# A change to a kernel

A Trainium2 kernel in raw Bass. Each change is traced through the code before it is run; then its result is given, and at the end why.

## The inputs

From the reference program:

~~~python
D_MODEL = 1024
BATCH = 1
SEQ = 512
DEPTH = 1
CHUNK = 64
LEFT_CHUNKS = 8
BAND = (LEFT_CHUNKS + 1) * CHUNK
N_HEADS = 8
HEAD_DIM = 64
D_ATTN = N_HEADS * HEAD_DIM
D_CONV = 512
CONV_K = 31
MAX_REL = 128
D_FF = 2816
FFN_CONV_K = 3
EPS = 1e-6
NEG_INF = -1e30
IN_WIDTHS = (D_ATTN, D_ATTN, D_ATTN, D_CONV, D_CONV, D_MODEL, D_MODEL)
D_IN = D_ATTN * 3 + D_CONV * 2 + D_MODEL * 2
DEPTH_2 = 2
N_MIXERS = 2
PLE_DIM = 256
NEG_BIG = -1e30
A_HEADS = 16
A_KV_HEADS = 4
A_GROUP = A_HEADS // A_KV_HEADS
A_HEAD_DIM = D_MODEL // A_HEADS
A_WIDTH = A_HEADS * A_HEAD_DIM
A_KV_WIDTH = A_KV_HEADS * A_HEAD_DIM
A_IN = A_WIDTH + 2 * A_KV_WIDTH + A_WIDTH
WINDOW = 128
BLOCK = 128
B_HEADS = 16
B_NOPE = 64
B_ROPE = 32
B_VDIM = 64
B_WIDTH = B_HEADS * B_VDIM
Q_LORA = 384
KV_LORA = 256
B_IN = Q_LORA + KV_LORA + B_ROPE + B_WIDTH
ROPE_THETA = 10000.0
Q_BLOCK = 128
N_A = (DEPTH_2 + 1) // 2
N_B = DEPTH_2 // 2
_drawn_inputs = setup_inputs
def setup_inputs(seed=0):
    out = dict(first_inputs(seed))
    for name, value in second_inputs(seed + 1).items():
        if name != "x":
            out[name + "_2"] = value
    return out
def setup_inputs(seed=0):
    import zlib
    import numpy as np
    out = dict(_drawn_inputs(seed))
    spreads = {}
    factors = {'b_ada': 3.992,
     'b_in': 8.0,
     'b_dw_conv': 8.0,
     'b_conv_ln': 8.0,
     'b_conv_o': 8.0,
     'b_dw_ffn': 8.0,
     'norm_g_2': 4.574,
     'a_sink_2': 64.0,
     'b_q_norm_2': 8.0,
     'b_kv_norm_2': 8.0,
     'ple_norm_g_2': 13.875}
    for name, (base, spread) in spreads.items():
        noise = np.random.default_rng([zlib.crc32(name.encode()), seed]).standard_normal(out[name].shape)
        drawn = base * np.exp(spread * noise) if base else spread * noise
        out[name] = __import__('jax').numpy.asarray(drawn.astype(out[name].dtype))
    for name, factor in factors.items():
        out[name] = (out[name] * factor).astype(out[name].dtype)
    return out
~~~

## The kernel

This version passes the check below. Parts that the changes do not touch are left out, as marked.

~~~python
from contextlib import ExitStack
import numpy as np
import concourse.bass as bass
from concourse import mybir
F32 = mybir.dt.float32
F32R = mybir.dt.float32r
ALU = mybir.AluOpType
ACT = mybir.ActivationFunctionType
AX = mybir.AxisListType
P = 128
TOK = 512
D = 1024
KT = D // P
# ... lines 14 to 18 left out
D_CONV = 512
CONV_K = 31
PAD = CONV_K - 1
CT = D_CONV // P
# ... lines 23 to 25 left out
FT = D_FF // P
# ... lines 27 to 35 left out
LOWEST = -3e38
# ... lines 37 to 39 left out
WEIGHT_LEAD = 3
# ... lines 41 to 56 left out
VO = {}
N_VECS = 0
# ... lines 59 to 62 left out
ADA_LATE = [2, 4, 3, 5]
# ... lines 64 to 92 left out
def build(nc, t_x, t_w, t_ada, t_vecs, t_ident, t_rope, t_rope_k, t_rel, t_alibi, t_sink, t_p, out):
    with ExitStack() as ctx:
# ... lines 95 to 97 left out
        def sem(name):
            return ctx.enter_context(nc.semaphore(name))
# ... lines 100 to 102 left out
        a_hi = nc.alloc_sbuf_tensor_at("a_hi", [P, KT, TOK], F32R, offset=a_at)
        a_lo = nc.alloc_sbuf_tensor_at("a_lo", [P, KT, TOK], F32R, offset=a_at + 4 * KT * TOK)
# ... lines 105 to 107 left out
        vecs = sb("vecs", [P, N_VECS])
        ident = sb("ident", [P, P])
        ones = sb("ones", [P, P])
        rope = sb("rope", [P, TOK])
        sink = sb("sink", [P, 2, A_HEADS])
        mod = sb("mod", [P, 6 * KT])
        gvec = sb("gvec", [P, 4 * KT])
        c_act = sb("c_act", [P, 2 * KT])
        rs = sb("rs", [P, 3, TOK])
        sq = sb("sq", [P, 2, TOK])
        tmp = sb("tmp", [P, 2, TOK])
# ... lines 119 to 123 left out
        def at(name, kib, shape, dt=F32):
            size = 4 * int(np.prod(shape[1:]))
            assert kib * 1024 + size <= arena_kib * 1024, name
            return nc.alloc_sbuf_tensor_at(name, shape, dt, offset=slab_at + int(kib * 1024))
        qk_hi, qk_lo = at("qk_hi", 0, [P, 8, TOK], F32R), at("qk_lo", 16, [P, 8, TOK], F32R)
        v_hi, v_lo = at("v_hi", 32, [P, NT, D_ATTN], F32R), at("v_lo", 40, [P, NT, D_ATTN], F32R)
        c_acc = at("c_acc", 48, [P, CT, TOK])
        u_pad = at("u_pad", 56, [P, CT, PAD + TOK])
        rel = at("rel", 65, [P, 2, TOK])
# ... lines 133 to 147 stand in the diff
        c_gate = at("c_gate", 97, [P, TOK])
        c_val, gel = sq[:, 1, :], sq[:, 0, :]
        y_d = at("y_d", 0, [P, KT, TOK])
# ... lines 151 to 177 left out
        kr_r = at("kr_r", 88, [P, TOK])
        ps = ctx.enter_context(nc.psum_tensor("ps", [P, 8, TOK], F32))
        consts_in, x_in, rel_in, sink_in = sem("consts_in"), sem("x_in"), [sem(f"rel_in{i}") for i in range(2)], sem("sink_in")
# ... lines 181 to 187 stand in the diff
        sq_ready, sq_used, stat_free, rs_ready = sem("sq_ready"), sem("sq_used"), sem("stat_free"), sem("rs_ready")
        tmp_w, hi_done = sem("tmp_w"), sem("hi_done")
        lin_done = sem("lin_done")
        dve_step, act_step, conv_step = sem("dve_step"), sem("act_step"), sem("conv_step")
        s_done, s_free, m_ready, e_done = sem("s_done"), sem("s_free"), sem("m_ready"), sem("e_done")
        v_half, r_ready, p_ready, p_ready_act, t_done, pt_hi_done, pt_ready = sem("v_half"), sem("r_ready"), sem("p_ready"), sem("p_ready_act"), sem("t_done"), sem("pt_hi_done"), sem("pt_ready")
        rel_ready = sem("rel_ready")
        h_ready = {n: sem("ready_" + n) for n in (
            "h1", "glu_sig", "glu", "conv", "cs", "rope_k", "qk", "v", "o1_half", "o1", "ln_mean", "cv", "gate_sig", "gate_a", "y", "y_f", "x_mix", "h2",
# ... lines 197 to 199 left out
        R = h_ready
        v_step = sem("v_step")
        def v(name, i=0, n=1):
            return vecs[:, VO[name] + i:VO[name] + i + n]
# ... lines 204 to 210 left out
        for f in range(CT):
            evicted.append((R["glu"], f + 1))
# ... lines 213 to 262 left out
        attn1 = Attn(H1, 0, half, lambda h: (qk_hi[half(h), h // 2, :], qk_lo[half(h), h // 2, :]),
# ... lines 264 to 305 left out
        def _(sp):
# ... lines 307 to 317 left out
            for k in range(KT):
                sp.wait_ge(R["fin"], k + 1)
                sp.dma_start(out[:, k, :], x[:, k, :]).then_inc(out_done, 16)
# ... lines 321 to 338 stand in the diff
                if h >= 2:
                    pool.wait_ge(m_ready, NT * (h - 1))
# ... lines 341 to 355 stand in the diff
                if layer == 0:
                    pool.wait_ge(R["x_ffn"], KT)
                    pool.dma_start(rope_k[:, :], t_rope_k).then_inc(R["rope_k"], 16)
# ... lines 359 to 362 left out
                else:
                    for g in range(16):
                        pool.wait_ge(R["q_t"], g + 1)
                        pool.tensor_tensor(q3_f[64:96, :], q3_f[64:96, :], q3_r[64:96, :], ALU.add).then_inc(R["q_r"], 1)
# ... lines 367 to 369 left out
        def _(pe):
# ... lines 371 to 385 left out
            def tiles(name, n, src, ready=None, base=0, kt=KT, per=1, between=None):
                for f in range(n):
                    o = free_bank(LT[name] + f)
                    w = weights(CH[name] + f // per)
                    for k in range(kt):
                        if ready is not None:
                            pe.wait_ge(ready, base + k + 1)
# ... lines 393 to 414 left out
            def square_sum(k, n):
# ... lines 416 to 419 left out
                pe.matmul(ps[:, STAT_BANK, :], ones[:, :], sq[:, q % 2, :], start=(k == 0), stop=(k == n - 1)).then_inc(sq_used, 1)
                squares[0] += 1
            def behind(f):
# ... lines 423 to 429 stand in the diff
                    m = pe.matmul(ps[:, MOD_BANK, j:j + 1], acc[:, P * j:P * j + P], ones[:, 0:1], start=True, stop=True)
                m.then_inc(mod_sum, 1)
            def scores(a, h, t):
# ... lines 433 to 440 left out
            def turn(a, h, t):
# ... lines 442 to 451 left out
                for s in range(b, e):
                    m = pe.transpose(ps[:, T_BANK + n % 2, P * s:P * s + P], a.p[:, n % 4, a.p_at + P * (s - b):a.p_at + P * (s - b) + P], ident[:, :])
# ... lines 454 to 467 left out
            def attention(a, before=None, after=None):
                pe.wait_ge(stat_free, events[0])
                for i in range(NT * a.heads + NT + (a in attn3)):
                    h, t = divmod(i, NT)
                    if h < a.heads:
                        if t == 0 and before is not None:
                            before(h)
                        scores(a, h, t)
                    if 0 <= i - 3 < NT * a.heads:
                        turn(a, *divmod(i - 3, NT))
                    if t % 2 == 1 and h >= 1 and a not in attn3:
                        values(a, h - 1, t // 2)
                    if after is not None:
                        after(h, t)
            A, B = (a_hi, a_lo), (b_hi, b_lo)
            pe.wait_ge(ones_set, 1)
            for k in range(KT):
                square_sum(k, KT)
            mod_group(0, acc_a[:, 0, :])
            mod_group(1, acc_a[:, 1, :])
            tiles("glu", 8, A, R["h1"])
            tiles("qk", 8, A)
            token_tiles(LT["v"], CH["v"], 4, A, D_ATTN, KT, 0)
            pe.wait_ge(R["qk"], 8)
# ... lines 492 to 498 stand in the diff
                    m.then_inc(R["ln_sum"], 1)
                if f == 11:
                    pe.wait_ge(R["ln_mean"], CT)
                    for k in range(CT):
                        square_sum(k, CT)
            tiles("gates", 2 * KT, A, between=conv_norm)
            pe.wait_ge(R["qk"], 8)
            pe.wait_ge(R["v"], NT)
# ... lines 507 to 512 stand in the diff
                    o = free_bank(LT["ac"] + 2 * f + j)
                    for k in range(CT):
                        if j:
# ... lines 516 to 523 stand in the diff
                    mod_group(4 + f // 4, acc_b)
            tiles("mix", KT, (y_hi, y_lo), R["y"], between=behind_mix)
            square_sum(KT - 1, KT)
            for k in range(KT):
                square_sum(k, KT)
            with pe.Fori(0, FT // 2) as i:
                for j in range(4):
# ... lines 531 to 534 left out
                    for k in range(KT):
                        if j == 0:
                            pe.wait_ge(R["h2"], k + 1)
                        m = mm3(ps[:, tile % LIN, :], cols(w, P * k), (a_hi[:, k, :], a_lo[:, k, :]), k == 0, k == KT - 1)
# ... lines 539 to 541 left out
            def down(k, n, slot, start, stop, ready):
                pe.wait_ge(w_lo_done, n)
                pe.wait_ge(R["g"], ready)
                w = w_hi[:, slot, :], w_lo[:, slot, :]
# ... lines 546 to 597 left out
            for hf in range(2):
# ... lines 599 to 624 left out
                keys(0)
                queries(0)
                queries(1)
                attention(a, before, after)
# ... lines 629 to 635 stand in the diff
                act.wait_ge(w_land[n % RAW], 16 * (n // RAW + 1))
                if n >= SLOTS:
                    act.wait_ge(*used_at[n - SLOTS])
                act.activation(w_hi[:, n % SLOTS, :], w_raw[:, n % RAW, :], ACT.Copy).then_inc(w_hi_done, 1)
            def hi_of_tmp(dst, n=None):
                act.wait_ge(tmp_w, tmps[0] + 1)
                act.activation(dst, tmp[:, tmps[0] % 2, :] if n is None else tmp[:, tmps[0] % 2, 0:n], ACT.Copy).then_inc(hi_done, 1)
                tmps[0] += 1
            def square(src, s, val):
                if s is not None:
                    act.wait_ge(s, val)
                q = sqs[0]
                if q >= 2:
                    act.wait_ge(sq_used, q - 1)
                act.activation(sq[:, q % 2, :], src, ACT.Square).then_inc(sq_ready, 1)
                sqs[0] += 1
            def rsqrt(n):
                act.wait_ge(sq_used, sqs[0])
                act.activation(rs[:, rss[0] % 3, :], ps[:, STAT_BANK, :], ACT.Ln, bias=EPS, scale=1.0 / n).then_inc(stat_free, 1)
                evs[0] += 1
                act.wait_ge(stat_free, evs[0])
                act.activation(rs[:, rss[0] % 3, :], rs[:, rss[0] % 3, :], ACT.Exp, scale=-0.5).then_inc(rs_ready, 1)
                rss[0] += 1
# ... lines 659 to 674 left out
            def norms(a, n):
# ... lines 676 to 680 left out
                act.activation(p, p, ACT.Copy, scale=col[:, 2, n % 4:n % 4 + 1]).then_inc(p_ready_act, 1)
            def turn_hi(a, h, t):
# ... lines 683 to 689 left out
                act.activation(a.pt[0][:, b:e, P * t:P * t + P],
                               ps[:, T_BANK + n % 2, P * b:P * e].rearrange("p (s q) -> p s q", q=P), ACT.Copy).then_inc(pt_hi_done, 1)
            def attention(a, outs, after=None, first=None):
                late = int(a in attn3)
                for i in range(NT * a.heads + NT + 2 + late):
                    h, t = divmod(i, NT)
                    if first is not None:
                        first(h, t)
                    if 0 <= i - 3 < NT * a.heads:
                        turn_hi(a, *divmod(i - 3, NT))
                    if h < a.heads:
                        exps(a, h, t)
                    if 0 <= i - 1 < NT * a.heads:
                        norms(a, a.n0 + i - 1)
                    if after is not None:
                        after(h, t)
                    if t == 1 + late and h >= 3 and h % 2 == 1:
# ... lines 707 to 719 stand in the diff
                tmps[0] += 1
            for f in range(CT):
                for j in range(2):
                    split(CH["glu"] + 2 * f + j + WEIGHT_LEAD)
                act.wait_ge(lin_done, LT["glu"] + 2 * f + 2)
                if f:
# ... lines 726 to 736 stand in the diff
            for j in range(2 * KT):
                split(CH["gates"] + j + WEIGHT_LEAD)
                act.wait_ge(lin_done, LT["gates"] + j + 1)
# ... lines 740 to 745 stand in the diff
                    rsqrt(D_CONV)
                if j == 13:
                    for k in range(CT):
# ... lines 749 to 751 left out
                        act.activation(sq[:, k % 2, :], c_acc[:, k, :], ACT.Sigmoid, bias=v("b_ln", k),
                                       scale=v("g_ln", k)).then_inc(R["cn_sig"], 1)
            act.wait_ge(R["gate_sig"], 2 * KT)
# ... lines 755 to 761 stand in the diff
                split(CH["ac"] + f + WEIGHT_LEAD)
                hi_of_tmp(y_hi[:, f, :])
            for k in range(KT):
                split(CH["mix"] + k + WEIGHT_LEAD)
                square(y_f[:, k, :], R["y_f"], k + 1)
            rsqrt(D)
            for k in range(KT):
                square(x[:, k, :], R["x_mix"], k + 1)
            rsqrt(D)
            act.wait_ge(gains, 4)
            for k in range(KT):
                act.wait_ge(tmp_w, tmps[0] + 1)
                act.activation(a_hi[:, k, :], tmp[:, tmps[0] % 2, :], ACT.Identity,
                               bias=mod[:, 3 * KT + k:3 * KT + k + 1]).then_inc(hi_done, 1)
                tmps[0] += 1
# ... lines 777 to 779 left out
            t0 = tmps[0]
            with act.Fori(0, FT // 2) as i:
                for pair in range(2):
                    for j in range(2):
# ... lines 784 to 787 left out
                        act.activation(w_hi[:, n % SLOTS, :], w_raw[:, n % RAW, :], ACT.Copy).then_inc(w_hi_done, 1)
                    act.wait_ge(tmp_w, i * 2 + (t0 + pair))
                    for j, (c, s, b_at, w_at) in enumerate(((c_val, R["u_val"], 0, 0), (c_gate[:, :], R["u_gate"], FT, FT))):
                        bank = (LT["up"] + 2 * pair + j) % LIN
                        act.wait_ge(lin_done, i * 4 + (LT["up"] + 2 * pair + j + 1))
                        act.activation(c, ps[:, bank, :], ACT.Identity,
                                       bias=vecs[:, bass.ds(i * 2 + (VO["b_dwf"] + b_at + pair), 1)],
                                       scale=vecs[:, bass.ds(i * 2 + (VO["w_dwf"] + 2 * 2 * FT + w_at + pair), 1)])
                        act.activation(u_ff[:, 2 * pair + j, U0:U0 + TOK], ps[:, bank, :], ACT.Copy).then_inc(s, 1)
                    act.wait_ge(R["cf_gate"], i * 4 + (2 * pair + 2))
                    act.activation(gel, c_gate[:, :], ACT.Gelu_apprx_tanh).then_inc(R["gel"], 1)
                    act.wait_ge(tmp_w, i * 2 + (t0 + pair + 1))
                    act.activation(g_hi.rearrange("p k n -> p (k n)")[:, bass.ds(i * (2 * TOK) + pair * TOK, TOK)],
                                   tmp[:, (t0 + pair) % 2, :], ACT.Copy).then_inc(hi_done, 1)
# ... lines 802 to 804 left out
            with act.Fori(0, (FT - 6) // 4) as i:
                for j in range(4):
# ... lines 807 to 809 left out
                    act.activation(w_hi[:, n % SLOTS, :], w_raw[:, n % RAW, :], ACT.Copy).then_inc(w_hi_done, 1)
# ... lines 811 to 815 left out
            def scaled_input(hi, gain, k, s, val):
                square(x[:, k, :], s, val)
                act.activation(hi[:, k, :], x[:, k, :], ACT.Identity, scale=v(gain, k)).then_inc(hi_done, 1)
# ... lines 819 to 827 left out
            for f in range(KT):
# ... lines 829 to 832 left out
                act.activation(zs[:, :], z2[:, f, :], ACT.Sigmoid).then_inc(R["z_sig"], 1)
# ... lines 834 to 869 left out
            for b in range(2):
                act.activation(k3_hi[64:96, b, :], kr_f[64:96, :], ACT.Copy).then_inc(hi_done, 1)
            for k in range(QT + KVT):
                hi_of_tmp(cq_hi[:, k, :] if k < QT else ck_hi[:, k - QT, :])
            for f in range(KT):
# ... lines 875 to 878 left out
                act.activation(zs3[:, :], z3[:, f, :], ACT.Sigmoid).then_inc(R["z_sigb"], 1)
            for hf in range(2):
                a = attn3[hf]
                split(CH[f"b_v{hf}"] + WEIGHT_LEAD)
                for t in range(NT):
                    act.wait_ge(lin_done, LT[f"b_v{hf}"] + t + 1)
                    act.activation(vb_hi[:, t, :], ps[:, (LT[f"b_v{hf}"] + t) % LIN, :], ACT.Copy).then_inc(hi_done, 1)
                def key_hi(h):
# ... lines 887 to 892 left out
                    act.activation(k3_hi[0:64, h % 2, :], src, ACT.Copy).then_inc(hi_done, 1)
                def query_hi(h):
# ... lines 895 to 897 left out
                    act.activation(q3_hi[0:96, h % 2, :], q3_f[0:96, :], ACT.Copy).then_inc(hi_done, 1)
# ... lines 899 to 915 left out
        def _(dve):
            tmps, his, lin, steps, taps, units, rss, evs = [0], [0], [0], [0], [0], [0], [0], [0]
            def split(n):
                if n >= N_CHUNKS:
                    return
                dve.wait_ge(w_hi_done, n + 1)
                dve.tensor_tensor(w_lo[:, n % SLOTS, :], w_raw[:, n % RAW, :], w_hi[:, n % SLOTS, :].bitcast(F32),
                                  ALU.subtract).then_inc(w_lo_done, 1)
            def step(ins):
                steps[0] += 1
                ins.then_inc(dve_step, 1)
                dve.wait_ge(dve_step, steps[0])
            def lo(dst, src, hi, ready):
                his[0] += 1
                dve.wait_ge(hi_done, his[0])
                return dve.tensor_tensor(dst, src, hi.bitcast(F32), ALU.subtract).then_inc(ready, 1)
            def tmp_slot():
                tmps[0] += 1
                return tmp[:, (tmps[0] - 1) % 2, :]
            def lo_of_tmp(dst, hi, ready, n=TOK):
                lo(dst, tmp[:, (tmps[0] - 1) % 2, 0:n], hi, ready)
# ... lines 937 to 939 left out
            def wait_rs():
                rss[0] += 1
                dve.wait_ge(rs_ready, rss[0])
                return rs[:, (rss[0] - 1) % 3, :]
# ... lines 944 to 957 stand in the diff
                    dve.scalar_tensor_tensor(acc, src, c_act[:, k:k + 1], acc, ALU.mult, ALU.add).then_inc(ada_used, 1)
            def mod_group(g):
                grp = (1, 0, *ADA_LATE)[g]
                dve.wait_ge(mod_sum, g + 1)
                dve.tensor_tensor(mod[:, KT * grp:KT * grp + KT], ps[:, MOD_BANK, 0:KT], v("b_ada", KT * grp, KT),
                                  ALU.add).then_inc(mod_ready, 1)
            def gain(i, name, grp, add):
                dve.scalar_tensor_tensor(gvec[:, KT * i:KT * i + KT], mod[:, KT * grp:KT * grp + KT], add, v(name, 0, KT),
                                         ALU.add, ALU.mult).then_inc(gains, 1)
# ... lines 967 to 981 stand in the diff
                b, e = a.spans[t]
                w, c = P * (e - b), n % 4
                s = ps[:, S_BANK + n % 2, 0:w]
# ... lines 985 to 988 left out
                if a is attn1:
# ... lines 990 to 993 left out
                    bias, least, dst = rel[:, h % 2, TOK - w:TOK], -LOWEST, p1[:, c, 0:w]
                else:
# ... lines 996 to 999 left out
                    bias, least, dst = alibi[:, h % 2, off:off + w], sink[:, 1, g:g + 1], minus_s[:, n % 2, 1:1 + w]
# ... lines 1001 to 1004 left out
                dve.tensor_tensor_reduce(dst, s, bias, -1.0, least, ALU.add, ALU.min, col[:, 0, c:c + 1]).then_inc(m_ready, 1)
# ... lines 1006 to 1009 left out
            def norms(a, n):
# ... lines 1011 to 1015 left out
                dve.tensor_scalar(p, p, col[:, 2, n % 4:n % 4 + 1], None, ALU.mult).then_inc(p_ready, 1)
            def turn_lo(a, h, t):
# ... lines 1018 to 1020 left out
                dve.tensor_tensor(a.pt[1][:, b:e, P * t:P * t + P],
                                  ps[:, T_BANK + n % 2, P * b:P * e].rearrange("p (s q) -> p s q", q=P),
                                  a.pt[0][:, b:e, P * t:P * t + P].bitcast(F32), ALU.subtract).then_inc(pt_ready, 1)
            def attention(a, outs, after=None, first=None):
                half_out, pair_lo = outs
                last = NT * a.heads
                late = int(a in attn3)
                for i in range(last + NT + 3 + late):
                    h, t = divmod(i, NT)
                    if first is not None:
                        first(h, t)
                    if h < a.heads:
                        maxima(a, h, t)
                    if 0 <= i - 1 < last:
                        inverse(a, a.n0 + i - 1)
                    if 0 <= i - 3 < last:
                        turn_lo(a, *divmod(i - 3, NT))
                    if 0 <= i - 1 < last:
                        norms(a, a.n0 + i - 1)
                    if t == late and 2 <= h < a.heads + 2:
                        half_out(h - 2)
                    if after is not None:
                        after(h, t)
                    if t == 2 + late and h >= 3 and h % 2 == 1:
                        pair_lo(h - 2)
            def outs_of(a, op, hi, lo_, half_sem, ready, base=0):
                def half_out(h):
                    rows = half(h)
                    m = op(h, rows, tmp[rows, tmps[0] % 2, :], bank(a.lin(h))[rows, :])
                    if h % 2 == 0:
                        m.then_inc(half_sem, 1)
                    else:
                        m.then_inc(tmp_w, 1)
                        tmps[0] += 1
# ... lines 1055 to 1067 stand in the diff
            mod_group(1)
# ... lines 1069 to 1083 stand in the diff
                    split(CH["glu"] + 2 * f + j + WEIGHT_LEAD)
                src = bank(LT["glu"] + 2 * f)
                dve.wait_ge(R["glu_sig"], f + 1)
                dve.scalar_tensor_tensor(u_pad[:, f, PAD:PAD + TOK], src, v("b_in", BI_GA + f), sig[:, :], ALU.add,
                                         ALU.mult).then_inc(R["glu"], 1)
            dve.wait_ge(R["glu"], CT)
            for f in range(8):
                split(CH["qk"] + f + WEIGHT_LEAD)
                src = bank(LT["qk"] + f)
# ... lines 1093 to 1099 stand in the diff
                conv_taps(5)
            for t in range(NT):
                lo(v_lo[:, t, :], bank(LT["v"] + t), v_hi[:, t, :], R["v"])
            def out1(h, rows, dst, src):
                return dve.tensor_scalar(dst, src, vecs[rows, VO["b_in"] + BI_V + h // 2:VO["b_in"] + BI_V + h // 2 + 1], None, ALU.add)
# ... lines 1105 to 1111 stand in the diff
                        dve.scalar_tensor_tensor(c_acc[:, k, :], ps[:, STAT_BANK, :], -1.0 / D_CONV, c_acc[:, k, :], ALU.mult,
                                                 ALU.add).then_inc(R["ln_mean"], 1)
                if j == 13:
                    r = wait_rs()
                    for k in range(CT):
                        dve.tensor_tensor(c_acc[:, k, :], c_acc[:, k, :], r, ALU.mult).then_inc(R["cn"], 1)
                    for k in range(CT):
                        dve.wait_ge(R["cn_sig"], k + 1)
                        dve.tensor_scalar(c_acc[:, k, :], c_acc[:, k, :], v("g_ln", k), v("b_ln", k), ALU.mult, ALU.add).then_inc(R["cn"], 1)
                        dve.wait_ge(R["cn"], CT + k + 1)
                        dve.tensor_tensor(c_acc[:, k, :], c_acc[:, k, :], sq[:, k % 2, :], ALU.mult).then_inc(R["cs"], 1)
# ... lines 1123 to 1133 stand in the diff
                slot = tmp_slot()
# ... lines 1135 to 1142 stand in the diff
                mod_unit()
                dve.tensor_copy(y_f[:, k, :], bank(LT["mix"] + k)).then_inc(R["y_f"], 1)
                if k % 4 == 3:
                    mod_group(4 + k // 4)
# ... lines 1147 to 1150 left out
            def residual(y, order, i, ready):
                r = wait_rs()
                dve.wait_ge(gains, 4)
                before = steps[0]
                for k in range(KT + 1):
                    if k < KT:
                        dve.scalar_tensor_tensor(y[:, k, :], y[:, k, :], gvec[:, KT * i + k:KT * i + k + 1], r, ALU.mult,
                                                 ALU.mult).then_inc(dve_step, 1)
                    if k:
                        dve.wait_ge(dve_step, before + k)
                        dve.tensor_tensor(x[:, k - 1, :], x[:, k - 1, :], y[:, k - 1, :], ALU.add).then_inc(ready, 1)
                steps[0] += KT
            dve.wait_ge(R["y_f"], KT)
# ... lines 1164 to 1171 stand in the diff
                    for j in range(2):
                        n = CH["up"] + 2 * pair + j + WEIGHT_LEAD
                        dve.wait_ge(w_hi_done, i * 4 + (n + 1))
                        dve.tensor_tensor(w_lo[:, n % SLOTS, :], w_raw[:, n % RAW, :], w_hi[:, n % SLOTS, :].bitcast(F32),
                                          ALU.subtract).then_inc(w_lo_done, 1)
                    for tap in (1, 0):
                        for j, (c, s, u_s, w_at) in enumerate(((c_val, R["cf_val"], R["u_val"], 0), (c_gate[:, :], R["cf_gate"], R["u_gate"], FT))):
# ... lines 1179 to 1182 left out
                            dve.scalar_tensor_tensor(c, u_ff[:, 2 * pair + j, tap:tap + TOK],
                                                     vecs[:, bass.ds(i * 2 + (VO["w_dwf"] + tap * 2 * FT + w_at + pair), 1)],
                                                     c, ALU.mult, ALU.add).then_inc(s, 1)
                    dve.wait_ge(R["gel"], i * 2 + (pair + 1))
                    dve.wait_ge(R["cf_val"], i * 4 + (2 * pair + 2))
                    slot = (t0 + pair) % 2
                    dve.tensor_tensor(tmp[:, slot, :], gel, c_val, ALU.mult).then_inc(tmp_w, 1)
                    dve.wait_ge(hi_done, i * 2 + (h0 + pair + 1))
                    at_k = bass.ds(i * (2 * TOK) + pair * TOK, TOK)
                    dve.tensor_tensor(g_lo.rearrange("p k n -> p (k n)")[:, at_k], tmp[:, slot, :],
                                      g_hi.rearrange("p k n -> p (k n)")[:, at_k].bitcast(F32), ALU.subtract).then_inc(R["g"], 1)
            tmps[0] += FT
            his[0] += FT
            for k in range(3):
                split(CH["down"] + k + WEIGHT_LEAD)
            with dve.Fori(0, (FT - 6) // 4) as i:
                for j in range(4):
                    n = CH["down"] + 3 + j + WEIGHT_LEAD
                    dve.wait_ge(w_hi_done, i * 4 + (n + 1))
                    dve.tensor_tensor(w_lo[:, n % SLOTS, :], w_raw[:, n % RAW, :], w_hi[:, n % SLOTS, :].bitcast(F32),
                                      ALU.subtract).then_inc(w_lo_done, 1)
# ... lines 1204 to 1209 left out
            def scaled_lo(lo_, hi, gain_, k, s, val, ready):
                his[0] += 1
                dve.wait_ge(s, val)
                dve.wait_ge(hi_done, his[0])
                dve.scalar_tensor_tensor(lo_[:, k, :], x[:, k, :], v(gain_, k), hi[:, k, :].bitcast(F32), ALU.mult,
                                         ALU.subtract).then_inc(ready, 1)
# ... lines 1216 to 1219 left out
            for f in range(KT):
                split(CH["a_q"] + f + WEIGHT_LEAD)
                src = bank(LT["a_q"] + f)
                slot = tmp_slot()
                dve.scalar_tensor_tensor(slot, src, HD ** -0.5, r, ALU.mult, ALU.mult).then_inc(tmp_w, 1)
                lo_of_tmp(b_lo[:, f, :], b_hi[:, f, :], R["q_a"])
            for f in range(2):
                split(CH["a_k"] + f + WEIGHT_LEAD)
                src = bank(LT["a_k"] + f)
                slot = tmp_slot()
                dve.tensor_tensor(slot, src, r, ALU.mult).then_inc(tmp_w, 1)
                lo_of_tmp(ka_lo[:, f, :], ka_hi[:, f, :], R["k_a"])
            def silu_tiles(name, z, sg, t_sem, sig_sem, ready):
                for f in range(KT):
                    split(CH[name] + f + WEIGHT_LEAD)
                    dve.tensor_tensor(z[:, f, :], bank(LT[name] + f), r, ALU.mult).then_inc(t_sem, 1)
                    dve.wait_ge(t_sem, f + 1)
                    dve.wait_ge(sig_sem, f + 1)
                    dve.tensor_tensor(z[:, f, :], z[:, f, :], sg[:, :], ALU.mult).then_inc(ready, 1)
# ... lines 1239 to 1244 left out
            for t in range(NT):
                src = bank(LT["a_v"] + t)
                slot = tmp_slot()
                dve.tensor_scalar(slot[:, 0:256], src[:, 0:256], rcol[:, t:t + 1], None, ALU.mult).then_inc(tmp_w, 1)
                lo_of_tmp(va_lo[:, t, :], va_hi[:, t, :], R["v_a"], 256)
            dve.wait_ge(sink_in, 16)
            dve.tensor_scalar(sink[:, 1, :], sink[:, 0, :], -1.0, None, ALU.mult).then_inc(R["z_a"], 1)
# ... lines 1252 to 1295 left out
            for part, (n0_, n_, name, hi, lo_) in enumerate(((0, QT, "q_norm", cq_hi, cq_lo), (QT, KVT, "kv_norm", ck_hi, ck_lo))):
                r2 = wait_rs()
                for k in range(n_):
                    slot = tmp_slot()
# ... lines 1300 to 1404 left out
def _constants():
# ... lines 1406 to 1408 left out
    rope = np.ones((P, TOK), np.float32)
# ... lines 1410 to 1414 left out
    return np.eye(P, dtype=np.float32), rope * np.float32((B_NOPE + B_ROPE) ** -0.5), rope, alibi
def kernel(**inputs):
# ... lines 1417 to 1419 left out
    ident, rope, rope_k, alibi = _constants()
# ... lines 1421 to 1447 left out
~~~

## The check

Each version is built for the chip and then run in the instruction-level simulator with its race detector on. The run must end, and the outputs must be finite and agree with the reference within bounds. A version can fail by a data race, a semaphore race, a deadlock, NaN or inf, wrong values, a read of memory that it has not written, or a refusal by the build. The simulator fills memory that was never written with NaN and refuses most reads of bytes that still belong to an earlier tile.

## Change 1, to the kernel above

~~~diff
--- before.py
+++ after.py
@@ -133,15 +133,17 @@
         p1 = at("p1", 69, [P, 4, TOK])
         pt1_hi, pt1_lo = at("pt1_hi", 77, [P, NT, TOK], F32R), at("pt1_lo", 85, [P, NT, TOK], F32R)
         ada_a = at("ada_a", 69, [P, 6, D])
-        ada_b = at("ada_b", 92, [P, 2, D])
+        ada_b = [at(f"ada_b{i}", kib, [P, D]) for i, kib in enumerate((92, 8, 12, 28, 96, 48))]
+        ada_p = at("ada_p", 96, [P, D])
         acc_a = at("acc_a", 48, [P, 2, D])
         acc_b = at("acc_b", 56, [P, D])
+        acc_p = at("acc_p", 60, [P, D])
         sig = at("sig", 93, [P, TOK])
         cv_hi, cv_lo = at("cv_hi", 32, [P, CT, TOK], F32R), at("cv_lo", 40, [P, CT, TOK], F32R)
         gate_t = at("gate_t", 77, [P, KT, TOK])
         gprod = at("gprod", 24, [P, 2, TOK])
         y_hi, y_lo = at("y_hi", 60, [P, KT, TOK], F32R), at("y_lo", 76, [P, KT, TOK], F32R)
-        y_f = at("y_f", 0, [P, KT, TOK])
+        y_f = at("y_f", 32, [P, KT, TOK])
         g_hi, g_lo = at("g_hi", 0, [P, FT, TOK], F32R), at("g_lo", 44, [P, FT, TOK], F32R)
         U0 = FFN_K - 1
         u_ff = at("u_ff", 88, [P, 4, U0 + TOK])
@@ -181,7 +183,9 @@
         alibi_in, p_in, out_done = [sem(f"alibi_in{i}") for i in range(2)], sem("p_in"), sem("out_done")
         w_land = [sem(f"w_land{i}") for i in range(RAW)]
         w_hi_done, w_lo_done, down_step = sem("w_hi_done"), sem("w_lo_done"), sem("down_step")
-        ada_land = [sem(f"ada_land{i}") for i in range(8)]
+        ada_land = [sem(f"ada_land{i}") for i in range(12)]
+        ada_p_land, ada_p_used, vecs_in, conv_step_p = sem("ada_p_land"), sem("ada_p_used"), sem("vecs_in"), sem("conv_step_p")
+        ada_p_prod, conv_prod = sem("ada_p_prod"), sem("conv_prod")
         ada_used = sem("ada_used")
         sig_c, c_ready, mod_sum, mod_ready, gains = sem("sig_c"), sem("c_ready"), sem("mod_sum"), sem("mod_ready"), sem("gains")
         ones_set, margins = sem("ones_set"), sem("margins")
@@ -321,18 +325,25 @@
             sp.wait_ge(out_done, 16 * KT)
         @block.gpsimd
         def _(pool):
-            pool.dma_start(vecs[:, :], t_vecs).then_inc(consts_in, 16)
-            pool.dma_start(x[:, :, :], t_x).then_inc(x_in, 16)
-            pool.dma_start(ident[:, :], t_ident).then_inc(consts_in, 16)
-            pool.dma_start(rope[:, :], t_rope).then_inc(consts_in, 16)
-            pool.memset(ones[:, :], 1.0).then_inc(ones_set, 1)
+            pool.dma_start(vecs[:, :], t_vecs).then_inc(vecs_in, 16)
             for u in range(16):
+                if u == 4:
+                    pool.dma_start(x[:, :, :], t_x).then_inc(x_in, 16)
+                    pool.memset(ones[:, :], 1.0).then_inc(ones_set, 1)
                 if u >= 6:
                     pool.wait_ge(ada_used, u - 5)
                 pool.dma_start(ada_a[:, u % 6, :], t_ada[(1, 0)[u // 8], u % 8]).then_inc(ada_land[u % 6], 16)
+            pool.dma_start(ident[:, :], t_ident).then_inc(consts_in, 16)
+            pool.dma_start(rope[:, :], t_rope).then_inc(consts_in, 16)
             pool.dma_start(sink[:, 0, :], t_sink.to_broadcast([P, A_HEADS])).then_inc(sink_in, 16)
             pool.wait_ge(mod_ready, 2)
             pool.memset(u_pad[:, :, 0:PAD], 0.0).then_inc(margins, 1)
+            pool.dma_start(ada_p[:, :], t_ada[ADA_LATE[0], 0]).then_inc(ada_p_land, 16)
+            for k in range(1, CONV_K):
+                pool.wait_ge(conv_prod, k + 1)
+                if k > 1:
+                    pool.wait_ge(conv_step_p, k - 1)
+                pool.tensor_tensor(c_acc[:, CT - 1, :], c_acc[:, CT - 1, :], sq[:, k % 2, :], ALU.add).then_inc(conv_step_p, 1)
             for h in range(H1):
                 if h == 0:
                     pool.wait_ge(R["qk"], 8)
@@ -341,15 +352,24 @@
                 pool.dma_start(rel[:, h % 2, :], t_rel[h]).then_inc(rel_in[h % 2], 16)
                 pool.wait_ge(rel_in[h % 2], 16 * (h // 2 + 1))
                 pool.memset(rel[0:CHUNK, h % 2, TOK - CHUNK:TOK], MASKED).then_inc(rel_ready, 1)
-            for u in range(32):
-                if u < 2:
+                pool.wait_ge(ada_p_prod, h + 1)
+                if h:
+                    pool.tensor_tensor(acc_p[:, :], acc_p[:, :], ada_p[:, :], ALU.add).then_inc(ada_p_used, 1)
+                    pool.wait_ge(ada_p_used, h)
+                if h + 1 < KT:
+                    pool.dma_start(ada_p[:, :], t_ada[ADA_LATE[0], h + 1]).then_inc(ada_p_land, 16)
+            n_late = len(ada_b)
+            for u in range(24):
+                if u == 0:
                     pool.wait_ge(lin_done, LT["o1"] + H1)
-                else:
-                    pool.wait_ge(ada_used, 16 + u - 1)
-                pool.dma_start(ada_b[:, u % 2, :], t_ada[ADA_LATE[u // 8], u % 8]).then_inc(ada_land[6 + u % 2], 16)
+                if u == 5:
+                    pool.wait_ge(R["cv"], CT)
+                if u >= n_late:
+                    pool.wait_ge(ada_used, 16 + u - n_late + 1)
+                pool.dma_start(ada_b[u % n_late][:, :], t_ada[ADA_LATE[1 + u // 8], u % 8]).then_inc(ada_land[6 + u % n_late], 16)
             pool.wait_ge(R["y"], KT)
             pool.dma_start(x[:, :, :], t_x).then_inc(x_in, 16)
-            pool.wait_ge(ada_used, 48)
+            pool.wait_ge(ada_used, 40)
             pool.wait_ge(R["y_f"], KT)
             pool.memset(u_ff[:, :, 0:U0], 0.0).then_inc(margins, 1)
             for layer in range(2):
@@ -423,7 +443,10 @@
                 if f:
                     square_sum(f - 1, KT)
             def mod_group(g, acc):
-                pe.wait_ge(ada_used, 8 * (g + 1))
+                if g == 2:
+                    pe.wait_ge(ada_p_used, KT - 1)
+                else:
+                    pe.wait_ge(ada_used, KT * (g + (g < 2)))
                 if g:
                     pe.wait_ge(mod_ready, g)
                 for j in range(KT):
@@ -492,7 +515,8 @@
             pe.wait_ge(R["v"], NT)
             def conv_norm(f):
                 if f == 9:
-                    pe.wait_ge(conv_step, CONV_K * CT)
+                    pe.wait_ge(conv_step, CONV_K * (CT - 1))
+                    pe.wait_ge(conv_step_p, CONV_K - 1)
                     pe.wait_ge(stat_free, events[0])
                     for k in range(CT):
                         m = pe.matmul(ps[:, STAT_BANK, :], ones[:, :], c_acc[:, k, :], start=(k == 0), stop=(k == CT - 1))
@@ -507,6 +531,7 @@
             attention(attn1)
             pe.wait_ge(pt_ready, n1)
             pe.wait_ge(R["o1"], H1 // 2)
+            mod_group(2, acc_p)
             for f in range(KT):
                 w = weights(CH["ac"] + f)
                 for j, src in enumerate(((qk_hi, qk_lo), (cv_hi, cv_lo))):
@@ -516,8 +541,7 @@
                             pe.wait_ge(R["cv"], k + 1)
                         m = mm3(o, cols(w, P * (CT * j + k)), (src[0][:, k, :], src[1][:, k, :]), k == 0, k == CT - 1)
                     m.then_inc(lin_done, 1)
-                if f % 4 == 3:
-                    mod_group(2 + f // 4, acc_b)
+            mod_group(3, acc_b)
             def behind_mix(f):
                 behind(f)
                 if f % 4 == 3:
@@ -629,7 +653,7 @@
             rest("b", A, B, R["o3"])
         @block.scalar
         def _(act):
-            tmps, his, sqs, rss, steps, evs = [0], [0], [0], [0], [0], [0]
+            tmps, sqs, rss, evs, prods = [0], [0], [0], [0], [0]
             def split(n):
                 if n >= N_CHUNKS:
                     return
@@ -707,13 +731,14 @@
                         outs(h // 2 - 1)
             def outs_of(bufs):
                 return lambda i: hi_of_tmp(bufs[:, i, :])
-            for n in range(WEIGHT_LEAD):
+            act.wait_ge(vecs_in, 16)
+            act.activation(c_act[:, KT:2 * KT], v("c", 0, KT), ACT.Sigmoid).then_inc(sig_c, 1)
+            for n in range(WEIGHT_LEAD - 1):
                 split(n)
-            act.wait_ge(consts_in, 48)
-            act.activation(c_act[:, KT:2 * KT], v("c", 0, KT), ACT.Sigmoid).then_inc(sig_c, 1)
             for k in range(KT):
                 square(x[:, k, :], x_in, 16)
             rsqrt(D)
+            split(WEIGHT_LEAD - 1)
             for k in range(KT):
                 act.wait_ge(tmp_w, tmps[0] + 1)
                 act.activation(a_hi[:, k, :], tmp[:, tmps[0] % 2, :], ACT.Identity, bias=mod[:, k:k + 1]).then_inc(hi_done, 1)
@@ -726,11 +751,24 @@
                     act.wait_ge(R["glu"], f)
                 act.activation(sig[:, :], ps[:, (LT["glu"] + 2 * f + 1) % LIN, :], ACT.Sigmoid,
                                bias=v("b_in", BI_GB + f)).then_inc(R["glu_sig"], 1)
+            def conv_products(n):
+                for k in range(prods[0], min(prods[0] + n, CONV_K)):
+                    src, w = u_pad[:, CT - 1, k:k + TOK], v("w_dw", k * CT + CT - 1)
+                    if k == 0:
+                        act.wait_ge(R["glu"], CT)
+                        act.activation(c_acc[:, CT - 1, :], src, ACT.Identity, bias=v("b_dw", CT - 1), scale=w).then_inc(conv_prod, 1)
+                    else:
+                        if k > 2:
+                            act.wait_ge(conv_step_p, k - 2)
+                        act.activation(sq[:, k % 2, :], src, ACT.Copy, scale=w).then_inc(conv_prod, 1)
+                    prods[0] = k + 1
             for f in range(8):
                 split(CH["qk"] + f + WEIGHT_LEAD)
                 hi_of_tmp(qk_hi[:, f, :])
+                conv_products(2)
             for j in range(4):
                 split(CH["v"] + j + WEIGHT_LEAD)
+                conv_products(2)
             for t in range(NT):
                 act.wait_ge(lin_done, LT["v"] + t + 1)
                 act.activation(v_hi[:, t, :], ps[:, (LT["v"] + t) % LIN, :], ACT.Copy).then_inc(hi_done, 1)
@@ -740,6 +778,7 @@
                 dst = x[:, j, :] if j < KT else gate_t[:, j - KT, :]
                 act.activation(dst, ps[:, (LT["gates"] + j) % LIN, :], ACT.Sigmoid,
                                bias=v("b_in", BI_A + j)).then_inc(R["gate_sig"], 1)
+                conv_products(2)
                 if j == 11:
                     for k in range(CT):
                         square(c_acc[:, k, :], R["ln_mean"], k + 1)
@@ -755,7 +794,12 @@
             for k in range(KT):
                 act.activation(gate_b[:, k, :], gate_t[:, k, :], ACT.Copy).then_inc(R["gate_sig"], 1)
             act.wait_ge(R["gate_sig"], 3 * KT)
-            attention(attn1, outs_of(qk_hi))
+            def ada_product(h, t):
+                if t == 2 and h < KT:
+                    act.wait_ge(ada_p_land, 16 * (h + 1))
+                    act.activation(ada_p[:, :] if h else acc_p[:, :], ada_p[:, :], ACT.Copy,
+                                   scale=c_act[:, h:h + 1]).then_inc(ada_p_prod, 1)
+            attention(attn1, outs_of(qk_hi), ada_product)
             for k in range(CT):
                 act.activation(cv_hi[:, k, :], c_acc[:, k, :], ACT.Copy).then_inc(hi_done, 1)
             for f in range(KT):
@@ -944,14 +988,15 @@
             def mod_unit():
                 u = units[0]
                 units[0] += 1
-                slot, turn = (u % 6, u // 6) if u < 16 else (6 + u % 2, (u - 16) // 2)
-                src = ada_a[:, u % 6, :] if u < 16 else ada_b[:, u % 2, :]
+                late = u - 16
+                slot, turn = (u % 6, u // 6) if late < 0 else (6 + late % len(ada_b), late // len(ada_b))
+                src = ada_a[:, u % 6, :] if late < 0 else ada_b[late % len(ada_b)][:, :]
                 acc = acc_a[:, u // 8, :] if u < 16 else acc_b[:, :]
                 dve.wait_ge(ada_land[slot], 16 * (turn + 1))
                 k = u % 8
                 if k == 0:
                     if u >= 24:
-                        dve.wait_ge(mod_sum, u // 8)
+                        dve.wait_ge(mod_sum, u // 8 + 1)
                     dve.tensor_scalar(acc, src, c_act[:, 0:1], None, ALU.mult).then_inc(ada_used, 1)
                 else:
                     dve.wait_ge(ada_used, u)
@@ -967,15 +1012,15 @@
             def conv_taps(n):
                 for _ in range(n):
                     i = taps[0]
-                    if i == CONV_K * CT:
+                    if i == CONV_K * (CT - 1):
                         return
                     taps[0] += 1
-                    k, f = divmod(i, CT)
+                    k, f = divmod(i, CT - 1)
                     src, w = u_pad[:, f, k:k + TOK], v("w_dw", k * CT + f)
                     if k == 0:
                         dve.tensor_scalar(c_acc[:, f, :], src, w, v("b_dw", f), ALU.mult, ALU.add).then_inc(conv_step, 1)
                     else:
-                        dve.wait_ge(conv_step, i - CT + 1)
+                        dve.wait_ge(conv_step, i - CT + 2)
                         dve.scalar_tensor_tensor(c_acc[:, f, :], src, w, c_acc[:, f, :], ALU.mult, ALU.add).then_inc(conv_step, 1)
             def maxima(a, h, t):
                 n = a.n0 + NT * h + t
@@ -1055,13 +1100,13 @@
                 def pair_lo(h):
                     lo_of_tmp(lo_[:, base + h // 2, :], hi[:, base + h // 2, :], ready)
                 return half_out, pair_lo
-            for n in range(WEIGHT_LEAD):
-                split(n)
-            dve.wait_ge(consts_in, 48)
+            dve.wait_ge(vecs_in, 16)
             dve.wait_ge(sig_c, 1)
             step(dve.tensor_tensor(c_act[:, 0:KT], v("c", 0, KT), c_act[:, KT:2 * KT], ALU.mult))
             for u in range(16):
                 mod_unit()
+                if u in (0, 2, 15):
+                    split((0, 2, 15).index(u))
             mod_group(0)
             dve.wait_ge(mod_ready, 1)
             gain(0, "g_pre_mix", 1, 1.0)
@@ -1069,15 +1114,21 @@
             r = wait_rs()
             dve.wait_ge(gains, 1)
             dve.wait_ge(mod_ready, 2)
-            def modulated(k, r, i, grp, ready):
-                slot = tmp_slot()
-                dve.scalar_tensor_tensor(slot, x[:, k, :], gvec[:, KT * i + k:KT * i + k + 1], r, ALU.mult, ALU.mult).then_inc(tmp_w, 1)
-                his[0] += 1
-                dve.wait_ge(hi_done, his[0])
-                dve.scalar_tensor_tensor(a_lo[:, k, :], slot, mod[:, KT * grp + k:KT * grp + k + 1], a_hi[:, k, :].bitcast(F32),
-                                         ALU.add, ALU.subtract).then_inc(ready, 1)
-            for k in range(KT):
-                modulated(k, r, 0, 0, R["h1"])
+            def modulated(r, i, grp, ready):
+                for k in range(KT + 1):
+                    if 2 <= k < KT:
+                        dve.wait_ge(ready, k - 1)
+                    if k < KT:
+                        dve.scalar_tensor_tensor(tmp_slot(), x[:, k, :], gvec[:, KT * i + k:KT * i + k + 1], r, ALU.mult,
+                                                 ALU.mult).then_inc(tmp_w, 1)
+                    if k:
+                        his[0] += 1
+                        dve.wait_ge(hi_done, his[0])
+                        dve.scalar_tensor_tensor(a_lo[:, k - 1, :], tmp[:, (tmps[0] - (2 if k < KT else 1)) % 2, :],
+                                                 mod[:, KT * grp + k - 1:KT * grp + k], a_hi[:, k - 1, :].bitcast(F32),
+                                                 ALU.add, ALU.subtract).then_inc(ready, 1)
+            modulated(r, 0, 0, R["h1"])
+            dve.wait_ge(consts_in, 32)
             dve.wait_ge(margins, 1)
             for f in range(CT):
                 for j in range(2):
@@ -1093,7 +1144,7 @@
                 slot = tmp_slot()
                 scale = HD ** -0.5 if f < 4 else 1.0
                 dve.tensor_scalar(slot, src, v("b_in", f), scale, ALU.add, ALU.mult).then_inc(tmp_w, 1)
-                conv_taps(5)
+                conv_taps(4)
                 lo_of_tmp(qk_lo[:, f, :], qk_hi[:, f, :], R["qk"])
             for j in range(4):
                 split(CH["v"] + j + WEIGHT_LEAD)
@@ -1105,7 +1156,7 @@
             for j in range(2 * KT):
                 split(CH["gates"] + j + WEIGHT_LEAD)
                 if j < 10:
-                    conv_taps(7)
+                    conv_taps(5)
                 if j == 10:
                     dve.wait_ge(R["ln_sum"], 1)
                     for k in range(CT):
@@ -1123,11 +1174,11 @@
             attention(attn1, outs_of(attn1, out1, qk_hi, qk_lo, R["o1_half"], R["o1"]))
             for k in range(CT):
                 lo(cv_lo[:, k, :], c_acc[:, k, :], cv_hi[:, k, :], R["cv"])
+            mod_group(2)
             for f in range(KT):
                 split(CH["ac"] + f + WEIGHT_LEAD)
                 t0 = LT["ac"] + 2 * f
                 dve.tensor_tensor(gprod[:, 0, :], bank(t0), x[:, f, :], ALU.mult).then_inc(R["gate_a"], 1)
-                mod_unit()
                 dve.scalar_tensor_tensor(gprod[:, 1, :], bank(t0 + 1), v("b_conv_o", f), gate_b[:, f, :], ALU.add,
                                          ALU.mult).then_inc(R["gate_a"], 1)
                 mod_unit()
@@ -1135,8 +1186,7 @@
                 dve.wait_ge(R["gate_a"], 2 * f + 2)
                 dve.tensor_tensor(slot, gprod[:, 0, :], gprod[:, 1, :], ALU.add).then_inc(tmp_w, 1)
                 lo_of_tmp(y_lo[:, f, :], y_hi[:, f, :], R["y"])
-                if f % 4 == 3:
-                    mod_group(2 + f // 4)
+            mod_group(3)
             for k in range(KT):
                 split(CH["mix"] + k + WEIGHT_LEAD)
                 mod_unit()
@@ -1164,8 +1214,7 @@
             dve.wait_ge(x_in, 32)
             residual(y_f, range(KT), 1, R["x_mix"])
             r = wait_rs()
-            for k in range(KT):
-                modulated(k, r, 2, 3, R["h2"])
+            modulated(r, 2, 3, R["h2"])
             t0, h0 = tmps[0], his[0]
             with dve.Fori(0, FT // 2) as i:
                 for pair in range(2):
~~~

### Trace

1. Hunks in order.
 - Layout: `ada_b` becomes six 4 KiB slots at 92, 8, 12, 28, 96, 48. `ada_p` goes to 96, `acc_p` to 60, `y_f` from 0 to 32.
 - Semaphores: `ada_land` grows to 12; six new names appear.
 - Pool: `vecs` uses `vecs_in`; x moves to u == 4; ident and rope come after the 16 loads. A loop adds conv channel tile 3, the `rel` loop accumulates `acc_p`, and the late loop has 24 units.
 - PE: new `mod_group` waits, conv wait split in two, groups 2 and 3 moved.
 - ACT: order at the start, `conv_products`, `ada_product`.
 - DVE: `mod_unit` slots, three conv tiles, pipelined `modulated`, groups 2 and 3 moved, one `mod_unit` fewer per ac tile.

2. Slot bytes. `qk_hi` is 0..16 KiB, `qk_lo` 16..32. The attention output replaces indices 0..3, so 0..8 and 16..24 stay live for the ac matmuls. Slots 8..16 and 28..32 hold the K half, whose last reader is the scores of head 7. Pool waits `lin_done, LT["o1"] + H1` and TensorE matmuls complete in program order, so those reads are over. `gprod` is 24..28, disjoint. Slot 5, 48..52, is `c_acc` 0 and 1; `if u == 5: pool.wait_ge(R["cv"], CT)` follows both the `cv_hi` and `cv_lo` reads. Slot 4 equals `ada_p`, and Pool itself waited `ada_p_used, 7` before it.

3. `y_f` at 32..48 covers `cv_hi` and `cv_lo`. Its first write follows `bank(LT["mix"])`, a matmul issued after all ac matmuls on PE, so they are complete. `y_hi` is 60..76, `y_lo` 76..92, `ada_b` 5 ends at 52: nothing touches 32..48. `g_hi` (0..44) and `g_lo` (44..88) are written only after the residual has read `y_f`.

4. `u_pad` takes 4*542*4 = 8672 bytes, 56..64.47. `acc_p` at 60..64 lies on its tiles 1 to 3. Could ACT write `acc_p` at h=0 while DVE taps still read? ACT passed `R["ln_mean"]` at j == 11. DVE gives that after `ln_sum`, which PE gives after `conv_step` 93 and `conv_step_p` 30. All tap reads precede it. `y_hi` tile 0 lands on `acc_p`, but its ac matmuls follow PE's `mod_group(2, acc_p)`.

5. Late unit counts. DVE makes 16 early units, 8 in ac and 16 in mix (one `mod_unit()` in front of a second printed one): 40, as in `pool.wait_ge(ada_used, 40)`. Load u ≥ 6 waits `16 + u - 6 + 1`, that is unit 16+(u-6) finished, the slot's last reader. u=6 waits 17; u=23 waits 34. Landing: late=6 gives slot 6, turn 1, wait 32; late=23 gives slot 11, turn 3, wait 64. One DMA is in flight per semaphore.

6. Groups. PE waits g=0: 8, g=1: 16, g=3: 24, g=4: 32, g=5: 40. At mix f=3 the DVE has made 24+8 = 32 units. Unit 24 waits `mod_sum` 4 and unit 32 waits 5, so `acc_b` is not overwritten before its sum. `ADA_LATE[0]` = 2 matches `grp` at g=2; `1 + u // 8` gives 4, 3, 5 for g=3, 4, 5.

7. PSUM for the earlier `mod_group(2)`: could the bank hold attention data? PE first waits `pt_ready, n1` and `R["o1"]`, after the last transpose and output reads. Score reads come before those. The bank number is not printed, but no attention reader remains. `mod_ready` 2 covers the bank's previous `mod_group` reader.

8. Conv on ACT and Pool. k=0 writes `c_acc[3]` after `R["glu"]` CT; that semaphore also implies the margin memset, since DVE waited `margins`. k=1 writes `sq[1]`; Pool waits `conv_prod` 2. k=2 writes `sq[0]`, Pool waits 3 and `conv_step_p` 1. k=3 waits `conv_step_p` 1, the reader of `sq[1]`; k=30 waits 28. The 8 earlier squares were consumed before `rsqrt`'s `sq_used` wait. Totals: 16 + 8 + 2 per gate reaches 31 at j=3. The squares at j=11 come after `ln_mean`, so `sq` is free. Pool `tensor_tensor` uses SBUF only; `acc_a` under `c_acc` was read before `mod_ready` 2, ahead of glu.

9. DVE taps: 93 in total. qk gives 32, v 20, and gates 5 each, reaching 93 at j=8, before DVE's `ln_sum` wait at j=10. The previous tap of the same tile is i-3, needing count i-2, and `i - CT + 2` is i-2.

10. `ada_p` chain. ACT at (h,2) waits land 16*(h+1). h=0 writes `acc_p`; Pool then reloads. h=1 scales in place, Pool waits prod 2, adds, waits used 1, reloads. At h=7 the add makes used 7, the value PE waits for; no reload follows. Every add is preceded by a wait on the previous one. The `Copy` with a column scale has the same form as the one in `norms`.

11. Could the Pool wait starve `rel`? Pool issues rel h before waiting prod h+1. ACT's (h,2) needs scores and maxima of head h and older turns, all served by rel h. Head h+1 waits until ACT passes (h,2), which does not need it. The conv loop ends when ACT reaches gates j=3, before attention. No cycle.

12. Start-up. ACT splits 0 and 1, squares, `rsqrt`, split 2. DVE's split 1 after u=2 needs only ACT's opening splits. Split 2 after u=15 needs PE square sums, which depend on x and `ones`, issued by Pool at u == 4 with no wait before them. Loads u ≥ 6 need DVE units already passed. The Trainium skill's page on DMA says the full increment means the data landed: `vecs_in` 16 and `consts_in` 32 are full totals. Ident reaches PE through DVE's wait. Any `consts_in` wait in left-out lines, or use of ACT's removed `his` and `steps`, cannot be seen.

13. `modulated`: k=0 fills slot 0; k=1 fills slot 1, then waits hi 1 and reads slot (2-2)%2 = 0. k=2 waits ready 1 before refilling slot 0, and its hi reader was awaited. k=7 waits ready 6 and reads slot 0 for tile 6; k=8 reads (8-1)%2 = 1 for tile 7. Both calls use fresh semaphores, h1 and h2; ACT takes the slots in the same order.

14. FFN start: the `u_ff` bytes 88..96.03 touch slots 0 and 4, and the memset waits `ada_used` 40 and `R["y_f"]`. `c_gate` at 97 is written by ACT after DVE's later results.

15. No fault follows from the printed lines. The riskiest new access is the load of slot 5 over `c_acc`, closed by `pool.wait_ge(R["cv"], CT)`, with `acc_p` over `u_pad` next, closed through `ln_mean`. The remaining doubt lies in unseen lines. The forecast is that the version passes.

Verdict before the run: it passes the check (chance of passing: 88 in 100).

### Result

The version passed the check.

## Why change 1 passed

A near version failed with a data race:

~~~text
RaceCondition: Single-core race (core 0)
WRITE(tmp) without proper synchronization with prior op READ(tmp) which is DVE instruction #26, but this WRITE is only synchronized with DVE instructions through #24.
Prior Instruction I-10105 : DVE TensorScalarPtr wait:S[hi_done]>=1 out=[dt.float32r@a_lo_50_set:[[4096, 128], [1, 512]]] in=[dt.float32@tmp_set:[[1024, 128], [1, 512]], dt.float32@mod_set:[[48, 128], [1, 1]], dt.float32@a_hi_49_set:[[4096, 128], [1, 512]]] op0=AluOpType.add reverse0=False op1=AluOpType.subtract reverse1=False apply_transpose=False is_tensor_scalar_addr=False is_scalar_tensor_tensor=True is_tensor_tensor_scan=False negate_second_output=False  update:S[ready_h1]++1
[cut]
~~~

From that version to this one:

~~~diff
--- before.py
+++ after.py
@@ -1117,4 +1117,6 @@
             def modulated(r, i, grp, ready):
                 for k in range(KT + 1):
+                    if 2 <= k < KT:
+                        dve.wait_ge(ready, k - 1)
                     if k < KT:
                         dve.scalar_tensor_tensor(tmp_slot(), x[:, k, :], gvec[:, KT * i + k:KT * i + k + 1], r, ALU.mult,
~~~

The place most easily broken is the software-pipelined `modulated`. It issues the product for tile k before the subtraction for tile k-1, so with two `tmp` slots the write for k=2 goes into slot 0, which the subtraction for tile 0 reads.

That subtraction is issued just before the write, on the same engine. Queue order does not stand in for completion: the message reports the pair although both are on DVE. It shows the write synchronized only through #24, while the reader is #26, a `TensorScalarPtr` that reads `tmp` and updates `ready_h1`.

The lines that differ are `if 2 <= k < KT:` and `dve.wait_ge(ready, k - 1)`. At k=2 the wait is for 1, exactly the increment of the tile 0 reader; at k=7 it is for 6, that of tile 5 in slot 1. At k=8 nothing is written to `tmp`.

The earlier kernel issued both operations of a tile in turn, so two slots left a whole tile between a reader and the next write of its slot. The `hi_done` wait of the tile between followed an ACT read of a product issued after that reader.

The other reused bytes are closed too: slot 5 over `c_acc` by `pool.wait_ge(R["cv"], CT)`, and `ada_p` by the `ada_p_prod` and `ada_p_used` waits.

On a chip. No chip run of this version is shown, and a pass in the simulator leaves that open.

The trace in hindsight. The forecast was right. Step 13 decided it: it ran the slots through k=8 and named the wait that protects slot 0, which the near version's message confirms. The recount gives 40 units, 93 DVE taps done at gate j=8, 31 products done at gate j=3, and slot 11 with a wait of 64. Step 7 did without the unprinted number of `MOD_BANK`. Step 12 left open unseen users of `consts_in` and of ACT's removed `his` and `steps`; the pass shows that the build and the race detector met no fault there. Step 15 ranked the slot 5 load as riskiest, while the near run failed at `tmp`.

To carry over. When a two-slot loop is pipelined so that the next write is issued right after the last reader, check that a semaphore wait covers that reader's own completion, even on one engine.
